# A change to a kernel

A Trainium2 kernel in Tile. Each change is traced through the code before it is run; then its result is given, and at the end why.

## The inputs

From the reference program:

~~~python
D_MODEL = 1024
BATCH = 1
SEQ = 256
DEPTH = 1
D_MIX = D_MODEL
HG_WIDTH = D_MIX // 2
HG_DK = 128
HG_DV = 128
HG_HEADS = HG_WIDTH // HG_DV
HG_CHUNK = 64
NSA_WIDTH = D_MIX - HG_WIDTH
NSA_DH = 64
NSA_HEADS = NSA_WIDTH // NSA_DH
NSA_KV_HEADS = 2
NSA_GROUP = NSA_HEADS // NSA_KV_HEADS
CMP_LEN = 32
CMP_STRIDE = 16
SLC_LEN = 64
SLC_TOPK = 16
WIN = 512
Q_BLOCK = 128
PLE_DIM = 256
PEER_HEADS = 8
PEER_NKEYS = 128
PEER_N = PEER_NKEYS * PEER_NKEYS
PEER_DKEY = 256
PEER_TOPK = 16
PEER_TOKEN_BLOCK = 128
EPS = 1e-6
KV_WIDTH = NSA_KV_HEADS * NSA_DH
SPLIT_SIZES = (HG_WIDTH, HG_WIDTH, HG_WIDTH, HG_WIDTH, NSA_WIDTH,
               KV_WIDTH, KV_WIDTH, KV_WIDTH, KV_WIDTH, KV_WIDTH, KV_WIDTH, 3 * NSA_HEADS)
SPLIT_POINTS = tuple(int(v) for v in np.cumsum(SPLIT_SIZES)[:-1])
D_IN = int(sum(SPLIT_SIZES))
DEPTH_2 = 2
GRID_W = 64
CTX_LEN = 256
N_MIXERS = 4
HEAD_DIM = 64
ROPE_THETA = 10000.0
NA_HEADS = 16
NA_WIN_H = 8
NA_WIN_W = 16
GQA_HEADS = 16
SWA_HEADS = 16
def setup_inputs(seed=0):
    out = dict(first_inputs(seed))
    for name, value in second_inputs(seed + 1).items():
        if name != "x":
            out[name + "_2"] = value
    return out
def setup_inputs(seed=0):
    import zlib
    import numpy as np
    out = dict(_drawn_inputs(seed))
    spreads = {}
    factors = {'hg_lb_logits': 5.987,
     'hg_out_norm': 4.235,
     'nsa_q_norm': 3.884,
     'nsa_k_norm': 4.191,
     'cmp_pe': 2.918,
     'nsa_out_norm': 3.095,
     'ffn_norm': 2.823,
     'ple_gate_norm': 8.0,
     'ada_b_2': 3.045,
     'norm_mix_2': 8.0,
     'norm_ffn_2': 8.0,
     'norm_final_2': 2.718,
     'na_rpb_2': 8.0,
     'gqa_q_gain_2': 8.0,
     'gqa_k_gain_2': 8.0}
    for name, (base, spread) in spreads.items():
        noise = np.random.default_rng([zlib.crc32(name.encode()), seed]).standard_normal(out[name].shape)
        drawn = base * np.exp(spread * noise) if base else spread * noise
        out[name] = __import__('jax').numpy.asarray(drawn.astype(out[name].dtype))
    for name, factor in factors.items():
        out[name] = (out[name] * factor).astype(out[name].dtype)
    return out
~~~

## The kernel

This version passes the check below. Parts that the changes do not touch are left out, as marked.

~~~python
import math
from contextlib import ExitStack, contextmanager
import numpy as np
import concourse.bass as bass
import concourse.tile as tile
from concourse import mybir
from concourse._compat import with_exitstack
import concourse._compat as _compat
def _warn_once_fixed(msg, *args, **kwargs):
    kwargs.pop("level", None)
    pass
_compat.warn_once_per_call_stack = _warn_once_fixed
_compat.log.warn_once_per_call_stack = _warn_once_fixed
try:
    import concourse.bass as _b
    _b.log.warn_once_per_call_stack = _warn_once_fixed
except Exception:
    pass
FT = mybir.dt.float32
FR = mybir.dt.float32r
BF = mybir.dt.bfloat16
I32 = mybir.dt.int32
U32 = mybir.dt.uint32
AF = mybir.ActivationFunctionType
OP = mybir.AluOpType
AX = mybir.AxisListType
PSUM = bass.MemoryType.PSUM
T = 256
D = 1024
KT = 8
EPS = 1e-6
BIG = 1e30
NADA = 32
AEV = 1
EARLY = 110
POOL_U = (32, 64)
NORM_ACT = (1, 4, 6)
TAIL = 3
OUT_N = "n"
OUT_G = "pp"
LATER = 2
DIAG = ()
DGE = "p"
OLO = "p"
DGB = 2
LAG_N = (3, 2)
LAG_G = (2, 3)
PB_N = 4
PROJ = 6
TWICE = "a"
WIDE = 6
SC_N = "va"
SC_G = "va"
PB_G = 4
AHEAD = 2
SUB_Q = ("v", "v")
SUB_KV = ("vp", "pv")
TURN = (3, 5)
ROPE = "vpv"
ROPE_Q = ("vpv", "vpv")
ROPE_Z = "vv"
SUBS = "pvv"
SQRT = "sqrt_and_others"
NA_O = ("pj pj s s".split(), "pt pt po po".split())
GQA_O = ("pj pj".split(), "s s".split())
E1 = 3
# ... lines 67 to 69 left out
C1 = 1
C2 = 2
ADA_BUFS = 4
HID = 2816
FTL = HID // 128
(G_MIX, G_FFN, G_PLE, G_NM0, G_NM1, G_NF0, G_NF1) = range(7)
class K:
    def __init__(self, ctx, tc, d, out, dbg):
        self.ctx, self.tc, self.nc, self.d, self.out, self.dbg = ctx, tc, tc.nc, d, out, dbg
        self.n = 0
        self.subs = [self.nc.gpsimd if c == "p" else self.nc.vector for c in SUBS]
        self.every = 0
        self.ada_keep = 48 - NADA
    def eng(self, c):
        return self.nc.gpsimd if c == "p" else self.nc.vector
    def pool(self, ctx, name, bufs, space=None):
        kw = {} if space is None else {"space": space}
        if space is None:
            kw["reuse_waits"] = "tile"
        return ctx.enter_context(self.tc.tile_pool(name=name, bufs=bufs, **kw))
    def uid(self, s):
        self.n += 1
        return f"{s}_{self.n}"
    def t(self, pool, shape, dt, tag, bufs=None):
        kw = {} if bufs is None else {"bufs": bufs}
        return pool.tile(shape, dt, name=self.uid(tag), tag=tag, **kw)
    @contextmanager
    def priority(self, p):
        p0, self.tc.cur_priority = self.tc.cur_priority, p
        yield
        self.tc.cur_priority = p0
    def dump(self, name, ap, dst=None):
        if name in self.dbg:
            o = self.dbg[name]
            self.nc.sync.dma_start(o if dst is None else dst(o), ap)
    def wload(self, src, shape=None, sub=None):
        nc = self.nc
        n = 1024 if shape is None else int(np.prod(shape))
        raw = self.t(self.wraw, [128, 1024], FT, "wraw")
        view = raw[:, :n]
        if shape is not None:
# ... lines 111 to 118 left out
    def psum(self, ctx, **banks):
        self.banks = banks
        self.pp = self.pool(ctx, self.uid("psum"), 1, PSUM)
        self.turn = dict(rot=0, acc=0)
    def bank(self, tag):
        return self.t(self.pp, [128, 512], FT, tag, self.banks[tag])
    def turns(self, tag, of):
        if tag in self.banks:
            return self.bank(tag)
        self.turn[tag] += 1
        return self.bank(of[self.turn[tag] % 2])
    def rot(self):
        return self.turns("rot", ("s", "pj"))
    def acc(self):
        return self.turns("acc", ("pt", "po"))
    def mm3(self, ps, a, b, first, last):
        mm = self.nc.tensor.matmul
        mm(ps, a[0], b[0], start=first, stop=False)
        mm(ps, a[0], b[1], start=False, stop=False)
        mm(ps, a[1], b[0], start=False, stop=last)
    def stat_cols(self, w, c0, x, N, ps, m=128):
        hi, lo = self.wunit(w, c0)
        self.stat_unit(hi, lo, x, N, ps)
    def wunit(self, w, c0, sub=None):
        return self.wload(w[:, c0:c0 + 128].rearrange("(k p) n -> p k n", p=128), (KT, 128), sub)
    def stat_unit(self, hi, lo, x, N, ps):
        self.stat_units([(hi, lo)], x, 0, N, [ps])
    def stat_units(self, ws, x, c0, N, pss):
        for k in range(KT):
            s = slice(k * 128, k * 128 + 128)
            for (hi, lo), ps in zip(ws, pss):
                self.mm3(ps, (hi[:, s], lo[:, s]), (x[0][:, k, c0:c0 + N], x[1][:, k, c0:c0 + N]), k == 0, k == KT - 1)
# ... lines 151 to 168 left out
        for i, (x, ps) in enumerate(zip(xs, pss)):
# ... lines 170 to 173 left out
    def preload(self, name):
        self.tc.keep_in_program_order(self.nc.scalar.preload_act_table_set(name))
    def rstd(self, src, groups=1, width=D, junk=None, keep=None):
        nc = self.nc
        sq = self.t(self.tmp, [128, 1024], FT, "sq") if junk is None else junk
# ... lines 179 to 192 left out
    def norm_t(self, hs, x, off, gain, shift=None, bank=None):
# ... lines 194 to 200 left out
        for k2 in range(KT // 2):
# ... lines 202 to 207 left out
            for j in range(2):
# ... lines 209 to 215 left out
                else:
                    if k % 8 in NORM_ACT:
                        nc.scalar.activation(p, p, AF.Identity, scale=gain[:, k:k + 1], bias=shift[:, k:k + 1])
                    else:
                        nc.vector.tensor_scalar(p, p, gain[:, k:k + 1], shift[:, k:k + 1], op0=OP.mult, op1=OP.add)
                    nc.scalar.activation(hi, p, AF.Copy)
                    nc.vector.tensor_sub(lo, p, hi.bitcast(FT))
    def bcast_row(self, pool, src, n, tag, bufs=None):
        t = self.t(pool, [128, n], FT, tag, bufs)
        self.nc.sync.dma_start(t[:], bass.AP(tensor=src.tensor, offset=src.offset, ap=[[0, 128], [1, n]]))
        return t
    def mixer(self):
        nc, d, tc = self.nc, self.d, self.tc
        with ExitStack() as ctx:
            self.psum(ctx, rot=4, nsa=3, ada=1)
            cc = self.cc
            self.tc.keep_in_program_order(nc.scalar.activation(cc[:], cc[:], AF.Silu))
            self.preload(SQRT)
            self.tmp = self.pool(ctx, "tmp", 1)
            P = self.pool(ctx, "mix", 1)
            W = self.pool(ctx, "mixw", 1)
# ... lines 237 to 255 left out
                    nc.vector.tensor_tensor(q_[:].rearrange("p (r g w) -> p g r w", r=4, g=2)[:, g],
                                            pss[i][:, g * 256:g * 256 + 256].rearrange("p (r w) -> p r w", r=4),
                                            r[:, g * 4:g * 4 + 4].unsqueeze(2).to_broadcast([128, 4, 64]), op=OP.mult)
                qn.append(q_)
            pss = [self.rot() for _ in range(2)]
            self.move_cols(w, 2560, 512, xs, pss)
            kv1 = []
            for i in range(2):
                t_ = self.t(P, [128, 512], FT, f"kv1{i}")
                nc.scalar.activation(t_[:], pss[i][:], AF.Copy)
                kv1.append(t_)
            pss = [self.rot() for _ in range(2)]
            self.move_cols(w, 3072, 280, xs, pss)
            kv2, gates = [], []
            for i in range(2):
                t_ = self.t(P, [128, 256], FT, f"kv2{i}")
                nc.scalar.activation(t_[:], pss[i][:, :256], AF.Copy)
                kv2.append(t_)
                g_ = self.t(P, [128, 8, 3], FT, f"gate{i}")
                nc.scalar.activation(g_[:].rearrange("p a b -> p (a b)"), pss[i][:, 256:280], AF.Sigmoid)
                gates.append(g_)
            kg = self.t(P, [128, 3], FT, "kg")
            nc.sync.dma_start(kg[:], d["kg"])
            dm = self.t(P, [128, 2, 256], FT, "dm")
            nc.sync.dma_start(dm[:], d["dm"])
            cdm = self.t(P, [128, 2, 2, 128], FT, "cdm")
            nc.sync.dma_start(cdm[:], d["cdm"])
            cw1 = self.t(P, [128, 2, 16, 64], FT, "cw1")
            nc.sync.dma_start(cw1[:], d["cw1"])
            cw2 = self.t(P, [64, 2, 64], FT, "cw2")
            nc.sync.dma_start(cw2[:], d["cw2"])
            cpe = self.t(P, [128, 2, 16], FT, "cpe")
            nc.sync.dma_start(cpe[:], d["cpe"])
            nsn = self.bcast_row(P, d["nsa_out_norm"], 512, "nsn")
            kcg = self.bcast_row(P, d["nsa_k_norm"], 64, "kcg")
            mixed = [self.t(P, [128, D], FT, f"mixed{i}") for i in range(2)]
            self.nsa(P, W, kg, dm, cdm, cw1, cw2, cpe, kcg, nsn, qn, kv1, kv2, gates, mixed)
            hgc = self.t(P, [128, 2, 4], FT, "hgc")
            nc.sync.dma_start(hgc[:], d["hgc"])
            cbm = self.t(P, [128, 128], I32, "cbm")
            nc.sync.dma_start(cbm[:], d["cbm"])
            hgn = self.bcast_row(P, d["hg_out_norm"], 512, "hgn")
            lt = self.t(P, [128, 6, 4], FT, "lt")
            nc.vector.tensor_tensor(lt[:, 0], hgc[:, 0], hgc[:, 1], op=OP.max)
            nc.vector.tensor_sub(lt[:, 1], hgc[:, 0], lt[:, 0])
            nc.vector.tensor_sub(lt[:, 2], hgc[:, 1], lt[:, 0])
            nc.scalar.activation(lt[:, 1:3], lt[:, 1:3], AF.Exp)
            nc.vector.tensor_add(lt[:, 3], lt[:, 1], lt[:, 2])
            nc.vector.reciprocal(lt[:, 3], lt[:, 3])
            nc.vector.tensor_mul(lt[:, 4], lt[:, 1], lt[:, 3])
            nc.vector.tensor_scalar(lt[:, 5], lt[:, 4], -1.0, 1.0, op0=OP.mult, op1=OP.add)
            forget = self.t(P, [128, 4, T], FT, "forget")
            key = self.t(P, [128, 4, T], FT, "key")
            query = self.t(P, [128, 4, T], FT, "query")
            for h in range(4):
                ps = self.rot()
                self.stat_cols(w, 512 + h * 128, x, T, ps[:, :T])
                if h % 2:
                    self.ada_step()
                nc.scalar.activation(forget[:, h], ps[:, :T], AF.Sigmoid)
                nc.vector.tensor_scalar(forget[:, h], forget[:, h], lt[:, 5, h:h + 1], lt[:, 4, h:h + 1],
# ... lines 317 to 320 left out
            for h in range(4):
                ps = self.rot()
                self.stat_cols(w, h * 128, x, T, ps[:, :T])
                if h % 2:
                    self.ada_step()
                nc.scalar.activation(query[:, h], ps[:, :T], AF.Silu)
            nc.vector.tensor_scalar(query[:], query[:], 128 ** -0.5, None, op0=OP.mult)
# ... lines 328 to 330 left out
            for i in range(2):
                t_ = self.t(P, [128, 512], FT, f"vi{i}")
                nc.scalar.activation(t_[:], pss[i][:], AF.Copy)
                vi.append(t_)
            pss = [self.rot() for _ in range(2)]
# ... lines 336 to 341 left out
            self.hgrn(P, W, cbm, forget, key, query, logf, vi, sg, mixed)
            self.ada_step(0)
            mT = (self.t(P, [128, KT, T], FR, "xhi"), self.t(P, [128, KT, T], FR, "xlo"))
            for k2 in range(KT // 2):
                ps = self.rot()
                for j in range(2):
                    for i in range(2):
                        nc.tensor.transpose(ps[:, j * 256 + i * 128:j * 256 + i * 128 + 128],
                                            mixed[i][:, (2 * k2 + j) * 128:(2 * k2 + j + 1) * 128], self.ident[:])
                hi = mT[0][:, 2 * k2:2 * k2 + 2].rearrange("p a b -> p (a b)")
                lo = mT[1][:, 2 * k2:2 * k2 + 2].rearrange("p a b -> p (a b)")
                nc.scalar.activation(hi, ps[:], AF.Copy)
                nc.vector.tensor_sub(lo, ps[:], hi.bitcast(FT))
            xs = [lambda k, i=i: (mT[0][:, k, i * 128:(i + 1) * 128], mT[1][:, k, i * 128:(i + 1) * 128])
# ... lines 356 to 366 left out
    def hgrn(self, P, W, cbm, forget, key, query, logf, vi, sg, mixed):
        nc = self.nc
        G = self.t(P, [128, 4, T], FT, "G")
# ... lines 370 to 407 left out
        S = {}
        S12 = self.t(P, [128, 4, T], FT, "query")
        for c in range(3):
# ... lines 411 to 413 left out
            for h in range(4):
                nc.tensor.matmul(ps[:, h * 128:h * 128 + 128], kin[rows, pr, h], vi[pr][rows, h * 128:h * 128 + 128],
                                 start=True, stop=True)
            S[c + 1] = S12[:, :, c * 128:c * 128 + 128] if c < 2 else self.t(P, [128, 4, 128], FT, "S")[:]
            ps4 = ps[:].rearrange("p (h t) -> p h t", h=4)
# ... lines 419 to 424 left out
        for pr in range(2):
            self.ada_step(H1)
            po = self.rot()
            for h in range(4):
                o = po[:, h * 128:h * 128 + 128]
                nc.tensor.matmul(o, aT[:, pr, h], vi[pr][:, h * 128:h * 128 + 128], start=(h == 0), stop=False,
                                 skip_group_check=True)
                for b in range(2):
                    c = 2 * pr + b
                    if c == 0:
                        continue
                    nc.tensor.matmul(po[b * 64:b * 64 + 64, h * 128:h * 128 + 128],
                                     q_in[:, h, c * 64:c * 64 + 64], S[c][:, h, :], start=False, stop=(h == 3),
                                     skip_group_check=True)
            r = self.rstd(po[:], 4, 128)
            o_ = mixed[pr][:, :512]
# ... lines 441 to 446 left out
    def nsa(self, P, W, kg, dm, cdm, cw1, cw2, cpe, kcg, nsn, qn, kv1, kv2, gates, mixed):
        nc = self.nc
        ident = self.ident
        qT = self.t(P, [128, 4, T], FT, "qT")
        for r2 in range(2):
            ps = self.bank("nsa")
            for j in range(2):
                r = 2 * r2 + j
                for i in range(2):
                    nc.tensor.transpose(ps[:, j * 256 + i * 128:j * 256 + i * 128 + 128],
                                        qn[i][:, r * 128:r * 128 + 128], ident[:])
            nc.vector.tensor_scalar(qT[:, 2 * r2:2 * r2 + 2].rearrange("p a b -> p (a b)"), ps[:],
                                    kg[:, 0:1], 0.125, op0=OP.mult, op1=OP.mult)
        KTl = self.t(P, [128, 2, T], FT, "KTl")
        kraw = self.t(P, [128, 2, 2, 128], FT, "kraw")
        for i in range(2):
            nc.vector.tensor_copy(kraw[:, i, 0], kv1[i][:, 256:384])
            nc.vector.tensor_copy(kraw[:, i, 1], kv2[i][:, 0:128])
        r = self.rstd(kraw[:].rearrange("p a b c -> p (a b c)"), 8, 64)
        k8 = kraw[:].rearrange("p a b (g d) -> p (a b g) d", d=64)
        nc.vector.tensor_tensor(k8, k8, r[:, :8].unsqueeze(2).to_broadcast([128, 8, 64]), op=OP.mult)
        ps = self.bank("nsa")
        for b in range(2):
            for i in range(2):
                nc.tensor.transpose(ps[:, b * 256 + i * 128:b * 256 + i * 128 + 128], kraw[:, i, b], ident[:])
        for b in range(2):
            nc.vector.tensor_scalar(KTl[:, b], ps[:, b * 256:b * 256 + 256], kg[:, 1 + b:2 + b], None, op0=OP.mult)
        ps = self.bank("nsa")
        for kind in range(2):
            for i in range(2):
                nc.tensor.transpose(ps[:, kind * 256 + i * 128:kind * 256 + i * 128 + 128],
                                    kv1[i][:, kind * 128:kind * 128 + 128], ident[:])
        st = self.t(P, [128, 2, 2, 128], FT, "cst")
        for g in range(2):
            for par in range(2):
                src = ps[g * 64:g * 64 + 64].rearrange("p (k t b) -> p k t b", k=2, b=2)[:, :, :, par]
                nc.scalar.activation(st[par * 64:par * 64 + 64, :, g], src, AF.Copy)
        self.ada_step(C1)
        hT = self.t(P, [64, 2, 32], FT, "chT")
        pk = []
        for kind in range(2):
            ph = self.bank("nsa")
            for j in range(16):
                src = st[:, kind, :, j:j + 8 * 14 + 1:8]
                nc.tensor.matmul(ph[:64, :30].rearrange("p (g n) -> p g n", g=2), cw1[:, kind, j], src,
                                 start=(j == 0), stop=(j == 15))
            pp = self.bank("nsa")
            for j in range(16):
                nc.tensor.matmul(pp[:64, :2], cw1[:, kind, j], cpe[:, kind, j:j + 1].to_broadcast([128, 2]),
                                 start=(j == 0), stop=(j == 15))
            pb = self.t(self.small, [128, 32], FT, "st")
            nc.vector.tensor_copy(pb[:64, 0:1], pp[:64, 0:1])
            nc.scalar.activation(hT[:, kind, :30], ph[:64, :30], AF.Gelu_apprx_tanh, bias=pb[:64, 0:1])
            self.ada_step(C2)
        kcT = self.t(P, [128, 16], FT, "kcT")
        vcm = self.t(P, [16, 2, 64], FT, "vcm")
        pc = self.bank("nsa")
        for g in range(2):
            nc.tensor.matmul(pc[:15, g * 64:g * 64 + 64], hT[:, 0, g * 15:g * 15 + 15], cw2[:, 0], start=True, stop=True)
        for g in range(2):
            nc.tensor.matmul(pc[:15, 128 + g * 64:128 + g * 64 + 64], hT[:, 1, g * 15:g * 15 + 15], cw2[:, 1],
                             start=True, stop=True)
        nc.scalar.activation(vcm[:15].rearrange("p g d -> p (g d)"), pc[:15, 128:256], AF.Copy)
        kcn = self.t(P, [16, 2, 64], FT, "kcn")
        sq = self.t(self.tmp, [128, 1024], FT, "sq")
        rr = self.t(self.small, [128, 32], FT, "st")
        nc.scalar.activation(sq[:15, :128], pc[:15, :128], AF.Square)
        nc.vector.reduce_sum(rr[:15, 0:2], sq[:15, :128].rearrange("p (g d) -> p g d", g=2), axis=AX.X)
        nc.vector.tensor_scalar(rr[:15, 2:4], rr[:15, 0:2], 1.0 / 64, EPS, op0=OP.mult, op1=OP.add)
        nc.scalar.activation(rr[:15, 4:6], rr[:15, 2:4], AF.Sqrt)
        nc.vector.reciprocal(rr[:15, 6:8], rr[:15, 4:6])
        nc.vector.tensor_tensor(kcn[:15], pc[:15, :128].rearrange("p (g d) -> p g d", g=2),
                                rr[:15, 6:8].unsqueeze(2).to_broadcast([15, 2, 64]), op=OP.mult)
        nc.vector.tensor_tensor(kcn[:15], kcn[:15], kcg[:15].unsqueeze(1).to_broadcast([15, 2, 64]), op=OP.mult)
        pt = self.bank("nsa")
        nc.tensor.transpose(pt[:, :15], kcn[:15].rearrange("p g d -> p (g d)"), ident[:15, :15])
        nc.vector.tensor_copy(kcT[:, :15], pt[:, :15])
        for i in range(2):
            nk = (i + 1) * 128
            PR = self.t(P, [128, 8, 2, nk], FT, f"PR{i}")
            mx = self.t(P, [128, 8, 2], FT, f"mx{i}")
            sm = self.t(P, [128, 8, 3], FT, f"sm{i}")
            pcs = [self.bank("nsa") for _ in range(2)]
            for r in range(4):
                for g in range(2):
                    nc.tensor.matmul(pcs[g][:, r * 16:r * 16 + 15], qT[g * 64:g * 64 + 64, r, i * 128:i * 128 + 128],
                                     kcT[g * 64:g * 64 + 64, :15], start=True, stop=True)
            sc = self.t(W, [128, 8, 16], FT, "sc")
            nc.vector.memset(sc[:], 0.0)
            c3 = lambda a: a.rearrange("p (h n) -> p h n", h=4)[:, :, :15]
            for g in range(2):
                nc.vector.tensor_tensor(sc[:, g * 4:g * 4 + 4, :15], c3(pcs[g][:, :64]),
                                        c3(cdm[:, i, 0, g * 64:g * 64 + 64]), op=OP.add)
            cm = self.t(self.small, [128, 32], FT, "st")
            nc.vector.tensor_reduce(cm[:, :8], sc[:, :, :15], AX.X, OP.max)
            nc.vector.tensor_tensor(sc[:, :, :15], sc[:, :, :15], cm[:, :8].unsqueeze(2).to_broadcast([128, 8, 15]),
# ... lines 543 to 547 left out
            for h in range(8):
                if h % 4 == 3:
                    self.ada_step(S1)
                g, r = divmod(h, 4)
                ps = self.bank("nsa")
                nc.tensor.matmul(ps[:, :2 * nk].rearrange("p (b k) -> p b k", b=2),
                                 qT[g * 64:g * 64 + 64, r, i * 128:i * 128 + 128],
                                 KTl[g * 64:g * 64 + 64, :, :nk], start=True, stop=True)
                nc.vector.scalar_tensor_tensor(PR[:, h], dm[:, i, :nk].unsqueeze(1).to_broadcast([128, 2, nk]),
                                               -(2.0 ** -(h + 1)), ps[:, :2 * nk].rearrange("p (b k) -> p b k", b=2),
                                               op0=OP.mult, op1=OP.add)
            nc.vector.tensor_reduce(mx[:], PR[:], AX.X, OP.max, negate=True)
            for h in range(8):
                for b in range(2):
                    nc.scalar.activation(PR[:, h, b], PR[:, h, b], AF.Exp, bias=mx[:, h, b:b + 1],
                                         accum_out=sm[:, h, 1 + b:2 + b])
            nc.vector.tensor_scalar(sm[:], sm[:], 1e-30, None, op0=OP.max)
# ... lines 565 to 567 left out
            nc.vector.tensor_tensor(sc[:], sc[:], sca[:, :, 0:1].to_broadcast([128, 8, 16]), op=OP.mult)
            pT = self.bank("nsa")
            for h in range(8):
                if h % 4 == 0:
                    pT = self.bank("nsa")
                    cT = self.t(W, [16, 4, 128], FT, "cT", bufs=2)
                nc.tensor.transpose(pT[:16, (h % 4) * 128:(h % 4) * 128 + 128], sc[:, h], ident[:])
                if h % 4 == 3:
                    nc.scalar.activation(cT[:].rearrange("p a b -> p (a b)"), pT[:16], AF.Copy)
                    if h == 3:
                        cT0 = cT
            cTs = [cT0, cT]
            po = self.bank("nsa")
            for h in range(8):
# ... lines 582 to 591 left out
                PT = self.t(W, [128, 4, 128], FT, "PT", bufs=2)
# ... lines 593 to 607 left out
            self.dump("o_nsa", mixed[i][:, 512:], lambda o: o[i * 128:(i + 1) * 128])
    def top16(self, pool, src, n, vals, idx):
        nc = self.nc
        nc.vector.max(vals[:, 0:8], src)
        nc.vector.max_index(idx[:, 0:8], vals[:, 0:8], src)
        rest = self.t(pool, [128, n], FT, f"rest{n}", bufs=2)
        nc.vector.match_replace(rest[:], vals[:, 0:8], src, -3.0e38)
        nc.vector.max(vals[:, 8:16], rest[:])
        nc.vector.max_index(idx[:, 8:16], vals[:, 8:16], rest[:])
    def peer(self):
        nc, d = self.nc, self.d
        with ExitStack() as ctx:
            P = self.pool(ctx, "peer", 1)
            x = (self.t(P, [128, KT, T], FR, "pxhi"), self.t(P, [128, KT, T], FR, "pxlo"))
            G = [self.t(P, [128, 64, T], FT, "Glo"), None]
            J = self.t(P, [128, 3, T], FT, "J")
# ... lines 624 to 642 left out
            with ExitStack() as cx:
                Q = self.pool(cx, "topk", 1)
# ... lines 645 to 671 left out
                for i in range(2):
# ... lines 673 to 713 left out
                    for c in range(3):
                        nc.tensor.transpose(ps[:, c * 128:c * 128 + 128], w[:, c], self.ident[:])
                    nc.scalar.activation(J[:, :, i * 128:i * 128 + 128], ps[:, :384].rearrange("p (c t) -> p c t", c=3),
                                         AF.Copy)
            P2 = self.pool(ctx, "peer2", 1)
            G[1] = self.t(P2, [128, 64, T], FT, "Ghi")
            ib = iota[:].unsqueeze(1).to_broadcast([128, 4, 128])
            for t0 in range(0, T, 4):
                A = self.t(P, [128, 4, 128], FT, "A", bufs=2)
                B = self.t(P, [128, 4, 128], FT, "B", bufs=2)
# ... lines 724 to 727 left out
                for k in range(4):
                    nc.scalar.activation(B[:, k], B[:, k], AF.Copy, scale=J[:, 2, t0 + k:t0 + k + 1])
                ps = self.acc()
                for k in range(4):
                    nc.tensor.matmul(ps[:, k * 128:k * 128 + 128], A[:, k], B[:, k], start=True, stop=True)
                n = u_done[0]
                pv = ps[:].rearrange("p (t e) -> p t e", t=4)
                for half in range(2):
                    m = min(max(n - 64 * half, 0), 64)
                    gv = G[half][:, :, t0:t0 + 4].rearrange("p e t -> p t e")
                    if m:
                        nc.vector.tensor_tensor(gv[:, :, :m], gv[:, :, :m], pv[:, :, half * 64:half * 64 + m], op=OP.mult)
                    if m < 64:
                        nc.scalar.activation(gv[:, :, m:], pv[:, :, half * 64 + m:half * 64 + 64], AF.Copy)
                tok_done[0] += 4
                u_tile()
# ... lines 744 to 746 left out
            for e in range(128):
                if e == EARLY:
                    self.early = self.tc.cur_priority
                if e % 2 == 0:
                    gh = self.t(P, [128, 2, T], FR, "A", bufs=2)
                    gl = self.t(P, [128, 2, T], FR, "B", bufs=2)
                    g = G[e // 64][:, e % 64:e % 64 + 2]
                    nc.scalar.activation(gh[:], g, AF.Copy)
                    nc.vector.tensor_sub(gl[:], g, gh[:].bitcast(FT))
                hi, lo = self.wload(d["v"][:, e])
                for i in range(2):
                    s = slice(i * 128, i * 128 + 128)
                    for n in range(2):
                        c = slice(n * 512, n * 512 + 512)
                        self.mm3(accs[i][n][:], (gh[:, e % 2, s], gl[:, e % 2, s]), (hi[:, c], lo[:, c]),
                                 e == 0, e == 127)
            for i in range(2):
                for n in range(2):
                    hh = self.h[i][:, n * 512:n * 512 + 512]
                    nc.vector.tensor_add(hh, hh, accs[i][n][:])
        for i in range(2):
            self.dump("h2", self.h[i][:], lambda o: o[i * 128:(i + 1) * 128])
    def ada_steps(self):
        nc, tc = self.nc, self.tc
        for layer in range(2):
            for n in range(3):
                ps = self.bank("ada" if "ada" in self.banks else "po")
                for k in range(KT):
                    pool = self.ada_pool
                    raw = [self.t(pool, [128, 1024], FT, "araw", bufs=ADA_BUFS) for _ in range(2)]
                    for j in range(2):
                        c = n * 2048 + j * 1024
                        nc.gpsimd.dma_start(raw[j][:], self.d["ada_w"][layer, k * 128:(k + 1) * 128, c:c + 1024])
                    for j in range(4):
                        i = nc.tensor.matmul(ps[32 * j:32 * j + 32, :], self.c32[:, k],
                                             raw[j // 2][:, (j % 2) * 512:(j % 2) * 512 + 512],
                                             start=k == 0, stop=k == KT - 1)
                        if j == 0:
                            tc.keep_in_program_order(i)
                    if k == KT - 1:
                        o = self.t(pool, [128, 512], FT, "m4")
                        tc.keep_in_program_order(nc.vector.tensor_copy(o[:], ps[:]))
                        for s in range(2):
                            nc.sync.dma_start(self.md[layer, s, n * 2048:(n + 1) * 2048].rearrange("(a b) -> a b", a=4),
                                              o[s:128:32])
                    yield
    def ada_step(self, n=1):
        for _ in range(n):
            if self.ada_left > self.ada_keep:
                self.ada_left -= 1
                next(self.adas, None)
    def ada(self, P, layer):
        nc, d = self.nc, self.d
        r2 = self.t(P, [48, 2, 128], FT, "r2")
        nc.sync.dma_start(r2[:], self.md[layer].rearrange("s (a b) -> a s b", b=128))
        b = self.t(P, [48, 128], FT, "adab")
        nc.sync.dma_start(b[:], d["ada_b"][layer])
        nc.vector.tensor_tensor(r2[:], r2[:], b[:].unsqueeze(1).to_broadcast([48, 2, 128]), op=OP.add)
        nc.sync.dma_start(self.md2[layer].rearrange("s (a b) -> a s b", b=128), r2[:])
        ps = self.bank("ada" if "ada" in self.banks else "po")
        for s in range(2):
            nc.tensor.transpose(ps[:, s * 48:s * 48 + 48], r2[:, s], self.ident[:48, :48])
        nc.vector.tensor_copy(self.mcol[:, layer].rearrange("p s n -> p (s n)"), ps[:, :96])
        for s in range(2):
            for j, g in enumerate((G_NM0 + layer, G_NF0 + layer)):
                sc = self.mcol[:, layer, s, 8 + 24 * j:16 + 24 * j]
                nc.vector.scalar_tensor_tensor(sc, sc, 1.0, self.gcol[:, g], op0=OP.add, op1=OP.mult)
    def mod(self, layer, stream, j):
        m = self.mcol[:, layer, stream]
        return m[:, 8 + 24 * j:16 + 24 * j], m[:, 24 * j:24 * j + 8]
    def gate_row(self, pool, layer, stream, j, tag):
        return self.bcast_row(pool, self.md2[layer, stream, 2048 + 3072 * j:3072 + 3072 * j], 1024, tag)
    def ple(self):
        nc, d = self.nc, self.d
        with ExitStack() as ctx:
            P = self.pool(ctx, "ple", 1)
            p = self.t(P, [128, 2, T], FT, "p")
            nc.sync.dma_start(p[:], d["pT"])
            px = (self.t(P, [128, 2, T], FR, "phi"), self.t(P, [128, 2, T], FR, "plo"))
            nc.scalar.activation(px[0][:], p[:], AF.Copy)
            nc.vector.tensor_sub(px[1][:], p[:], px[0][:].bitcast(FT))
            self.norm_t(self.h, self.x, 0, self.gcol[:, G_PLE], bank="pt")
            xs = self.rows(self.x, 2)
            pxs = self.rows(px, 2)
            for n in range(2):
                pp = [self.bank("po") for _ in range(2)]
                self.move_cols(d["ple_proj"], n * 512, 512, pxs, pp, kt=2)
                pg = [self.bank("pt") for _ in range(2)]
                self.move_cols(d["ple_gate_w"], n * 512, 512, xs, pg, tail=TAIL * n)
                for i in range(2):
                    s = self.t(P, [128, 512], FT, "sig", bufs=2)
                    nc.scalar.activation(s[:], pg[i][:], AF.Sigmoid)
                    nc.vector.tensor_mul(s[:], s[:], pp[i][:])
                    hh = self.h[i][:, n * 512:n * 512 + 512]
                    nc.vector.tensor_add(hh, hh, s[:])
        for i in range(2):
            self.dump("h3", self.h[i][:], lambda o: o[i * 128:(i + 1) * 128])
    def rows(self, x, n, off=0):
        return [lambda k, i=i: (x[0][:, k, off + i * 128:off + i * 128 + 128],
                                x[1][:, k, off + i * 128:off + i * 128 + 128]) for i in range(n)]
    def residual(self, pool, w, kt, rows, streams, gates, banks, then):
        nc = self.nc
        hs = [h for t, _ in streams for h in t]
        for n in range(2):
            pss = [self.bank(b) for b in banks[n]]
            def done(i):
                y = self.t(pool, [128, 512], FT, "resid", bufs=2)
                nc.vector.tensor_mul(y[:], pss[i][:], gates[i // 2][:, n * 512:n * 512 + 512])
                hh = hs[i][:, n * 512:n * 512 + 512]
                nc.vector.tensor_add(hh, hh, y[:])
                if n and i % 2:
                    then(*streams[i // 2])
            self.move_cols(w, n * 512, 512, rows, pss, kt=kt, tail=TAIL * n, preload=SQRT if n else None, done=done)
    def norm_mod(self, layer, j):
        return lambda hs, s: self.norm_t(hs, self.x, 256 * s, *self.mod(layer, s, j), bank=None if s else "acc")
    def ffn_start(self, layer):
        w_in = self.d["ffn_w_in"][layer]
        self.ws = [self.wunit(w_in, c, sub) for c, sub in zip((0, HID, 128), self.subs)]
        self.wps = [self.rot() for _ in self.ws]
    def ffn_first(self, s):
        c = slice(256 * s, 256 * s + 256)
        self.stat_units(self.ws, self.x, 256 * s, 256, [ps[:, c] for ps in self.wps])
    def ffn(self, layer, streams, then):
        nc, d = self.nc, self.d
        N = 256 * len(streams)
        w_in, w_out = d["ffn_w_in"][layer], d["ffn_w_out"][layer]
        x = self.x
        with ExitStack() as ctx:
            P = self.pool(ctx, f"ffnh{layer}", 1)
            H = (self.t(P, [128, FTL, N], FR, "Hhi"), self.t(P, [128, FTL, N], FR, "Hlo"))
# ... lines 877 to 894 left out
    def split(self, hi, lo, ps, scale=None):
        nc = self.nc
        if scale is None:
            nc.scalar.activation(hi, ps, AF.Copy)
            nc.vector.tensor_sub(lo, ps, hi.bitcast(FT))
        else:
            nc.scalar.activation(hi, ps, AF.Copy, scale=scale)
            nc.vector.scalar_tensor_tensor(lo, ps, scale, hi.bitcast(FT), op0=OP.mult, op1=OP.subtract)
    def split_later(self, pool, hi, lo, ps, rows, how):
        nc = self.nc
        if how == "n":
            return self.split(hi, lo, ps)
        y = self.t(pool, [128, T], FT, "later", bufs=LATER)
        nc.scalar.activation(y[rows], ps, AF.Copy)
        if how == "pp":
            nc.gpsimd.tensor_copy(hi, y[rows])
        else:
            nc.scalar.activation(hi, y[rows], AF.Copy)
        nc.gpsimd.tensor_sub(lo, y[rows], hi.bitcast(FT))
    def stack(self, x, ps, scale=None):
        nc = self.nc
        for b in range(2):
            r, o = slice(64 * b, 64 * b + 64), slice(64 - 64 * b, 128 - 64 * b)
            if scale is None:
                nc.scalar.activation(x[b][r], ps[r], AF.Copy)
                nc.vector.tensor_sub(x[b][o], ps[r], x[b][r].bitcast(FT))
            else:
                nc.scalar.activation(x[b][r], ps[r], AF.Copy, scale=scale)
                nc.vector.scalar_tensor_tensor(x[b][o], ps[r], scale, x[b][r].bitcast(FT),
                                               op0=OP.mult, op1=OP.subtract)
    def twice(self, x, lo, ps):
        nc = self.nc
        for b in range(2):
            r, o = slice(64 * b, 64 * b + 64), slice(64 - 64 * b, 128 - 64 * b)
            nc.scalar.activation(x[b][r], ps[r], AF.Copy)
            if TWICE == "p":
                nc.gpsimd.tensor_copy(x[b][o], x[b][r])
            elif TWICE == "a":
                nc.scalar.activation(x[b][o], ps[r], AF.Copy)
            else:
                nc.sync.dma_start(x[b][o], x[b][r])
            nc.vector.tensor_sub(lo[r], ps[r], x[b][r].bitcast(FT))
    def heads(self, pool, group, q, k, v, out, nk, first, last, bias=None, wide=False, scale=SC_N, pb=PB_N, ones=None, lag=LAG_N):
        nc = self.nc
        nkt = nk // 128
# ... lines 940 to 961 left out
        def turn(i):
            s = slice(i * 128, i * 128 + 128)
            p = p_[i]
            if not PT:
                PT.extend(self.t(pool, [128, 4, T], FR, tag, bufs=2) for tag in ("PTh", "PTl"))
            pt = self.bank("pt")
            for kt in range(nkt):
                nc.tensor.transpose(pt[:, kt * 128:kt * 128 + 128], p[:, kt * 128:kt * 128 + 128], self.ident[:])
            v3 = pt[:, :nk].rearrange("p (k q) -> p k q", k=nkt)
            self.split(PT[0][:, :nkt, s], PT[1][:, :nkt, s], v3)
# ... lines 972 to 986 left out
    def interleave(self, heads, others):
        todo = [(at, -1, j, f) for j, (at, f) in enumerate(others)]
        todo += [(2 * n + at, n, j, f) for n, parts in enumerate(heads) for j, (at, f) in enumerate(parts)]
        for _, _, _, f in sorted(todo, key=lambda x: x[:3]):
            f()
    def na(self):
# ... lines 993 to 995 left out
        with ExitStack() as ctx:
            P = self.pool(ctx, "na", 1)
            oT = (self.t(P, [128, KT, 512], FR, "oThi"), self.t(P, [128, KT, 512], FR, "oTlo"))
            with ExitStack() as cx:
                X = self.pool(cx, "nax", 1)
                V = (self.t(X, [128, 4, D], FR, "Vhi"), self.t(X, [128, 4, D], FR, "Vlo"))
                def values(s, n, bank):
                    pss = [self.bank(bank) for _ in range(2)]
                    self.move_cols(w, 2048 + n * 512, 512, self.rows(x, 2, 256 * s), pss)
                    c = slice(n * 512, n * 512 + 512)
                    for i in range(2):
                        self.split(V[0][:, 2 * s + i, c], V[1][:, 2 * s + i, c], pss[i][:])
# ... lines 1008 to 1015 left out
                A = self.pool(cx, "naa", 1)
                parts, group = {}, []
                def project(p):
                    Q = [self.t(A, [128, 512], FR, f"Q{b}", bufs=2) for b in range(2)]
# ... lines 1020 to 1036 left out
                    def done(po):
                        self.split_later(A, oT[0][r, p, j], oT[1][r, p, j], po[:64, :T], r, OUT_N)
# ... lines 1039 to 1045 left out
            R = self.pool(ctx, "nar", 1)
# ... lines 1047 to 1049 left out
            def then(hs, s):
                if s == 0:
                    self.ffn_start(0)
                    self.ffn_first(1)
                norm(hs, s)
# ... lines 1055 to 1059 left out
        def then(hs, s):
            if s == 0:
                self.kv = self.gqa_kv(1, "pj")
            norm(hs, s)
# ... lines 1064 to 1067 left out
    def gqa_kv(self, s, bank):
        pss = [self.bank(bank) for _ in range(2)]
        self.move_cols(self.d["gqa_w_qkv"], 1024, 512, self.rows(self.x, 2, 256 * s), pss, subs=SUB_KV[s])
        return pss
    def gqa(self):
        nc, d = self.nc, self.d
        w = d["gqa_w_qkv"]
        with ExitStack() as ctx:
            P = self.pool(ctx, "gqa", 1)
            oT = (self.t(P, [128, KT, T], FR, "oThi"), self.t(P, [128, KT, T], FR, "oTlo"))
            x = self.x
            with ExitStack() as cx:
# ... lines 1080 to 1082 left out
                A = self.pool(cx, "gqaa", 1)
# ... lines 1084 to 1091 left out
                def rotate(y, out, n, j, i, on=ROPE):
                    t2 = self.t(A, [128, 512], FT, "rt", bufs=2)
                    self.eng(on[0]).tensor_tensor(t2[:, :n * 64].rearrange("p (h w) -> p h w", h=n), y,
                                            tab[:, j, i, 0].unsqueeze(1).to_broadcast([128, n, 64]), op=OP.mult)
                    t3 = self.t(A, [128, 512], FT, "rt2", bufs=2)
                    y5 = y.rearrange("p h (a b c) -> p h a b c", a=2, b=2)
                    o5 = t3[:, :n * 64].rearrange("p (h a b c) -> p h a b c", h=n, a=2, b=2)
                    s4 = tab[:, j, i, 1].rearrange("p (a b c) -> p a b c", a=2, b=2)
                    for b in range(2):
                        self.eng(on[1 + b]).tensor_tensor(o5[:, :, :, b], y5[:, :, :, 1 - b],
                                                s4[:, :, b].unsqueeze(1).to_broadcast([128, n, 2, 16]), op=OP.mult)
                    return t2, t3
                KTt = [self.t(A, [128, 2, 512], FR, f"KT{g}") for g in range(2)]
                KTl = self.t(A, [128, 2, 512], FR, "KTl")
                V = (self.t(A, [128, 4, 256], FR, "Vhi"), self.t(A, [128, 4, 256], FR, "Vlo"))
# ... lines 1107 to 1127 left out
                Q = [self.t(A, [128, 2, 4, T], FR, f"Q{g}") for g in range(2)]
                def queries(m, bank):
                    pss = [self.bank(bank) for _ in range(2)]
                    self.move_cols(w, m * 512, 512, self.rows(x, 2), pss, subs=SUB_Q[m])
                    return pss
                def turned(m, i, src, r):
                    y = self.t(A, [128, 512], FT, "qy", bufs=2)
                    y3 = y[:].rearrange("p (h w) -> p h w", h=8)
# ... lines 1136 to 1155 left out
                    def done(po):
                        if h not in DIAG:
                            self.split_later(A, oT[0][ro, h // 2], oT[1][ro, h // 2], po[:64, :T], ro, OUT_G)
                            return
                        y = self.t(A, [128, T], FT, f"kn{h // 2 % 4}")
                        nc.scalar.activation(y[ro], po[:64, T:], AF.Copy)
                        nc.vector.tensor_mul(y[ro], y[ro], po[:64, :T])
                        nc.scalar.activation(oT[0][ro, h // 2], y[ro], AF.Copy)
                        self.eng(OLO).tensor_sub(oT[1][ro, h // 2], y[ro], oT[0][ro, h // 2].bitcast(FT))
# ... lines 1165 to 1174 left out
                def project():
                    later["q"] = queries(1, "pj")
                    later["r"] = [self.rstd(ps[:], 8, 64, keep=self.t(A, [128, 32], FT, f"r{i}"))
                                  for i, ps in enumerate(later["q"])]
# ... lines 1179 to 1181 left out
            R = self.pool(ctx, "gqar", 1)
# ... lines 1183 to 1185 left out
            def then(hs, s):
                self.ffn_start(1)
                norm(hs, s)
# ... lines 1189 to 1192 left out
        with ExitStack() as ctx:
            P = self.pool(ctx, "fin", 1)
# ... lines 1195 to 1200 left out
    def setup(self):
# ... lines 1202 to 1211 left out
        for i in range(2):
            h = self.t(self.consts, [128, D], FT, f"h{i}")
            nc.sync.dma_start(h[:], d["x"][i * 128:(i + 1) * 128])
            self.h.append(h)
        self.ident = self.t(self.consts, [128, 128], FT, "ident")
        nc.sync.dma_start(self.ident[:], d["ident"])
        dram = self.pool(ctx, "dram", 1, bass.MemoryType.DRAM)
        self.md = self.t(dram, [2, 2, 6 * D], FT, "md")
# ... lines 1220 to 1223 left out
    def run(self, stage=99):
# ... lines 1225 to 1229 left out
        if stage >= 3:
            P = self.pool(self.ctx, "main", 1)
            self.x = (self.t(P, [128, KT, 512], FR, "xhi"), self.t(P, [128, KT, 512], FR, "xlo"))
            self.tmp = self.ntmp = self.pool(self.ctx, "ntmp", 1)
            P = self.pool(self.ctx, "hcp", 1)
            self.hc = []
            for i in range(2):
                h = self.t(P, [128, D], FT, f"hc{i}")
                self.nc.gpsimd.dma_start(h[:], self.d["ctx"][i * 128:(i + 1) * 128])
                self.hc.append(h)
            self.na()
            self.gqa()
def layouts(inp):
    a = {k: np.asarray(v) for k, v in inp.items()}
    f = np.float32
    C = np.ascontiguousarray
    o = {}
    o["x"] = a["x"][0]
    o["w_in"] = a["w_in"][0]
    o["w_out"] = a["w_out"][0]
    o["ident"] = np.eye(128, dtype=f)
    col = lambda v: v.reshape(8, 128).T
    o["gcol"] = C(np.stack([col(a["mix_norm"][0]), col(a["ffn_norm"][0]), col(a["ple_gate_norm"][0]),
                            col(a["norm_mix_2"][0]), col(a["norm_mix_2"][1]),
                            col(a["norm_ffn_2"][0]), col(a["norm_ffn_2"][1])], 1))
    o["hgc"] = C(a["hg_lb_logits"].reshape(2, 4, 128).transpose(2, 0, 1))
    kn = a["nsa_k_norm"][0]
    dup = lambda v: np.concatenate([v, v])
    o["kg"] = C(np.stack([dup(a["nsa_q_norm"][0]), dup(kn[1]), dup(kn[2])], 1))
    o["nsa_k_norm"] = kn[0]
    o["hg_out_norm"] = a["hg_out_norm"][0]
    o["nsa_out_norm"] = a["nsa_out_norm"][0]
    s, t = np.arange(128)[:, None], np.arange(128)[None, :]
    o["cbm"] = ((s // 64 == t // 64) & (s <= t)).astype(np.int32)
    dm = np.zeros((128, 2, 256), f)
    cdm = np.zeros((128, 2, 2, 8, 16), f)
    p = np.arange(128)
    slopes = 2.0 ** -np.arange(1, 9)
    for i in range(2):
        dist = (i * 128 + p)[:, None] - np.arange(256)[None]
        dm[:, i] = np.where(dist >= 0, dist, BIG)
        dc = (i * 128 + p)[:, None] - (np.arange(15) * 16 + 31)[None]
        cdm[:, i, 0, :, :15] = np.where(dc[:, None] >= 0, -slopes[None, :, None] * dc[:, None], -BIG)
        cdm[:, i, 1, :, :15] = (dc[:, None] >= 0)
    o["dm"], o["cdm"] = dm, cdm.reshape(128, 2, 2, 128)
    o["cw1"] = C(a["cmp_w1"][0].reshape(2, 16, 128, 64).transpose(2, 0, 1, 3))
    o["cw2"] = C(a["cmp_w2"][0].transpose(1, 0, 2))
    o["wq"] = a["peer_wq"][0]
    o["keysT"] = C(a["peer_keys"][0].reshape(16, 128, 128).transpose(2, 0, 1))
    o["uT"] = C(a["peer_u"][0].reshape(128, 128, 8, 128).transpose(1, 3, 2, 0)).reshape(128, 128, 1024)
    o["v"] = a["peer_v"][0].reshape(128, 128, 1024)
    o["iota"] = np.broadcast_to(np.arange(128, dtype=f), (128, 128)).copy()
    o["pT"] = C(a["p"][0, 0].T.reshape(2, 128, T).transpose(1, 0, 2))
    o["ple_proj"], o["ple_gate_w"] = a["ple_proj"][0], a["ple_gate_w"][0]
    o["ctx"] = a["ctx_2"][0]
    o["cc"] = C(np.stack([a["c_2"][0], a["c_ctx_2"]], 1).reshape(8, 128, 2).transpose(1, 0, 2))
    o["ada_w"] = a["ada_w_2"]
    o["ada_b"] = a["ada_b_2"].reshape(2, 48, 128)
    o["ffn_w_in"], o["ffn_w_out"] = a["ffn_w_in_2"], a["ffn_w_out_2"]
    o["na_w_qkv"], o["na_w_o"] = a["na_w_qkv_2"][0], a["na_w_o_2"][0]
    o["gqa_w_qkv"], o["gqa_w_o"] = a["gqa_w_qkv_2"][0], a["gqa_w_o_2"][0]
    o["norm_final"] = a["norm_final_2"]
    qr, qc = np.arange(256)[:, None] // 64, np.arange(256)[:, None] % 64
    kr, kc = np.arange(256)[None] // 64, np.arange(256)[None] % 64
    start = np.clip(qc - 8, 0, 48)
    inside = (kc >= start) & (kc < start + 16)
    pad = np.concatenate([a["na_rpb_2"][0].reshape(16, -1), np.full((16, 1), -BIG, f)], 1)
    at = np.where(inside, (kr - qr + 7) * 31 + np.clip(kc - qc + 15, 0, 30), 15 * 31)
    o["na_bias"] = C(pad[:, at].reshape(8, 2, 2, 128, 256).transpose(0, 3, 1, 2, 4))
    half = 32
    inv = (f(1.0) / (f(10000.0) ** (np.arange(0, half, 2, dtype=f) / f(half)))).astype(f)
    tt = np.arange(T)
    rope = np.zeros((T, 2, 2, 2, 16), f)
    for x, pos in enumerate((tt // 64, tt % 64)):
        ang = pos.astype(f)[:, None] * inv
        for y in range(2):
            rope[:, 0, x, y] = np.cos(ang)
            rope[:, 1, x, y] = np.sin(ang) * (-1 if y == 0 else 1)
    o["rope"] = C(rope.reshape(2, 128, 2, 64).transpose(1, 0, 2, 3))
    sw = lambda v: C(v.reshape(2, 2, 16)[:, ::-1]).reshape(64)
    gq, gk = a["gqa_q_gain_2"][0], a["gqa_k_gain_2"][0]
    o["gqa_gain"] = np.stack([gq, sw(gq), gk, sw(gk)])
    o["cpe"] = C(a["cmp_pe"][0].reshape(2, 16, 128).transpose(2, 0, 1))
    return o
@with_exitstack
def build(ctx, tc, d, out, dbg=None, stage=99):
    K(ctx, tc, d, out, dbg or {}).run(stage)
def kernel(**inputs):
# ... lines 1318 to 1321 left out
    for name, a in layouts(inputs).items():
        a = np.ascontiguousarray(a)
        arrays[f"in_{name}"] = a
        args[name] = nc.dram_tensor(f"in_{name}", a.shape, mybir.dt.from_np(a.dtype), kind="ExternalInput").ap()
    out = nc.dram_tensor("out_0_dram", (1, T, D), FT, kind="ExternalOutput").ap()
# ... lines 1327 to 1331 left out
~~~

## The check

Each version is built for the chip and then run in the instruction-level simulator with its race detector on. The run must end, and the outputs must be finite and agree with the reference within bounds. A version can fail by a data race, a semaphore race, a deadlock, NaN or inf, wrong values, a read of memory that it has not written, or a refusal by the build. The simulator fills memory that was never written with NaN and refuses most reads of bytes that still belong to an earlier tile. Tile gives a tile its slot at its first write; tiles of one tag take their slots in the order in which the code first writes them, while other ready work may be reordered; a deadlock over slots is found when the kernel is built.

## Change 1, to the kernel above

~~~diff
--- before.py
+++ after.py
@@ -36,6 +36,7 @@
 POOL_U = (32, 64)
 NORM_ACT = (1, 4, 6)
 TAIL = 3
+GATE = 2
 OUT_N = "n"
 OUT_G = "pp"
 LATER = 2
@@ -280,9 +281,9 @@
             nc.sync.dma_start(dm[:], d["dm"])
             cdm = self.t(P, [128, 2, 2, 128], FT, "cdm")
             nc.sync.dma_start(cdm[:], d["cdm"])
-            cw1 = self.t(P, [128, 2, 16, 64], FT, "cw1")
+            cw1 = self.t(P, [128, 16, 128], FT, "cw1")
             nc.sync.dma_start(cw1[:], d["cw1"])
-            cw2 = self.t(P, [64, 2, 64], FT, "cw2")
+            cw2 = self.t(P, [128, 64], FT, "cw2")
             nc.sync.dma_start(cw2[:], d["cw2"])
             cpe = self.t(P, [128, 2, 16], FT, "cpe")
             nc.sync.dma_start(cpe[:], d["cpe"])
@@ -482,30 +483,31 @@
                 src = ps[g * 64:g * 64 + 64].rearrange("p (k t b) -> p k t b", k=2, b=2)[:, :, :, par]
                 nc.scalar.activation(st[par * 64:par * 64 + 64, :, g], src, AF.Copy)
         self.ada_step(C1)
-        hT = self.t(P, [64, 2, 32], FT, "chT")
-        pk = []
+        hT = self.t(P, [128, 32], FT, "chT")
+        ph = self.bank("nsa")
+        for j in range(16):
+            nc.tensor.matmul(ph[:, :60].rearrange("p (k n) -> p k n", n=15), cw1[:, j],
+                             st[:, :, :, j:j + 8 * 14 + 1:8].rearrange("p k g n -> p (k g) n"),
+                             start=(j == 0), stop=(j == 15))
+        self.ada_step(C2)
+        pp = self.bank("nsa")
+        for j in range(16):
+            nc.tensor.matmul(pp[:, :2], cw1[:, j], cpe[:, :, j], start=(j == 0), stop=(j == 15))
         for kind in range(2):
-            ph = self.bank("nsa")
-            for j in range(16):
-                src = st[:, kind, :, j:j + 8 * 14 + 1:8]
-                nc.tensor.matmul(ph[:64, :30].rearrange("p (g n) -> p g n", g=2), cw1[:, kind, j], src,
-                                 start=(j == 0), stop=(j == 15))
-            pp = self.bank("nsa")
-            for j in range(16):
-                nc.tensor.matmul(pp[:64, :2], cw1[:, kind, j], cpe[:, kind, j:j + 1].to_broadcast([128, 2]),
-                                 start=(j == 0), stop=(j == 15))
+            rows = slice(64 * kind, 64 * kind + 64)
             pb = self.t(self.small, [128, 32], FT, "st")
-            nc.vector.tensor_copy(pb[:64, 0:1], pp[:64, 0:1])
-            nc.scalar.activation(hT[:, kind, :30], ph[:64, :30], AF.Gelu_apprx_tanh, bias=pb[:64, 0:1])
-            self.ada_step(C2)
+            nc.vector.tensor_copy(pb[rows, 0:1], pp[rows, kind:kind + 1])
+            nc.scalar.activation(hT[rows, :30], ph[rows, 30 * kind:30 * kind + 30], AF.Gelu_apprx_tanh,
+                                 bias=pb[rows, 0:1])
+        self.ada_step(C2)
         kcT = self.t(P, [128, 16], FT, "kcT")
         vcm = self.t(P, [16, 2, 64], FT, "vcm")
         pc = self.bank("nsa")
-        for g in range(2):
-            nc.tensor.matmul(pc[:15, g * 64:g * 64 + 64], hT[:, 0, g * 15:g * 15 + 15], cw2[:, 0], start=True, stop=True)
-        for g in range(2):
-            nc.tensor.matmul(pc[:15, 128 + g * 64:128 + g * 64 + 64], hT[:, 1, g * 15:g * 15 + 15], cw2[:, 1],
-                             start=True, stop=True)
+        for kind in range(2):
+            rows = slice(64 * kind, 64 * kind + 64)
+            for g in range(2):
+                c = 128 * kind + 64 * g
+                nc.tensor.matmul(pc[:15, c:c + 64], hT[rows, g * 15:g * 15 + 15], cw2[rows], start=True, stop=True)
         nc.scalar.activation(vcm[:15].rearrange("p g d -> p (g d)"), pc[:15, 128:256], AF.Copy)
         kcn = self.t(P, [16, 2, 64], FT, "kcn")
         sq = self.t(self.tmp, [128, 1024], FT, "sq")
@@ -774,6 +776,8 @@
                 for k in range(KT):
                     pool = self.ada_pool
                     raw = [self.t(pool, [128, 1024], FT, "araw", bufs=ADA_BUFS) for _ in range(2)]
+                    if layer == n == k == 0 and GATE >= 0:
+                        nc.gpsimd.tensor_copy(raw[0][:, :1], self.h[GATE][:, :1] if GATE < 2 else self.ident[:, :1])
                     for j in range(2):
                         c = n * 2048 + j * 1024
                         nc.gpsimd.dma_start(raw[j][:], self.d["ada_w"][layer, k * 128:(k + 1) * 128, c:c + 1024])
@@ -1272,8 +1276,8 @@
         cdm[:, i, 0, :, :15] = np.where(dc[:, None] >= 0, -slopes[None, :, None] * dc[:, None], -BIG)
         cdm[:, i, 1, :, :15] = (dc[:, None] >= 0)
     o["dm"], o["cdm"] = dm, cdm.reshape(128, 2, 2, 128)
-    o["cw1"] = C(a["cmp_w1"][0].reshape(2, 16, 128, 64).transpose(2, 0, 1, 3))
-    o["cw2"] = C(a["cmp_w2"][0].transpose(1, 0, 2))
+    o["cw1"] = C(a["cmp_w1"][0].reshape(2, 16, 128, 64).transpose(2, 1, 0, 3)).reshape(128, 16, 128)
+    o["cw2"] = a["cmp_w2"][0].reshape(128, 64)
     o["wq"] = a["peer_wq"][0]
     o["keysT"] = C(a["peer_keys"][0].reshape(16, 128, 128).transpose(2, 0, 1))
     o["uT"] = C(a["peer_u"][0].reshape(128, 128, 8, 128).transpose(1, 3, 2, 0)).reshape(128, 128, 1024)
~~~

### Trace

1. The diff, hunk by hunk.
- Constants: adds `GATE = 2`.
- `mixer` loads: `cw1` becomes [128, 16, 128] (was [128, 2, 16, 64]), `cw2` becomes [128, 64] (was [64, 2, 64]); pool `P`, same tags.
- `nsa`, first layer: `hT` becomes [128, 32]; one `ph` group over `ph[:, :60]` and one `pp` group over `pp[:, :2]`, both tag "nsa" (3 banks); per `kind`, `pb[rows]` (tag "st") and `hT[rows, :30]`; `ada_step(C2)` calls moved.
- `nsa`, second layer: four matmuls into `pc[:15, c:c + 64]` from `hT[rows]` and `cw2[rows]`.
- `ada_steps`: one GpSimd copy into `raw[0][:, :1]` (tag "araw") before its first DMA.
- `layouts`: new host layouts of `cw1` and `cw2`.

2. Host layouts. `cmp_w1[0].reshape(2, 16, 128, 64).transpose(2, 1, 0, 3)` is [p, j, kind, c], reshaped to (128, 16, 128): column `kind*64 + c` of `cw1[:, j]` holds the old `cw1[p, kind, j, c]`. The old `cw2` was `transpose(1, 0, 2)` of a [2, 64, 64] array; the new reshape puts kind 0 on partitions 0-63 and kind 1 on 64-127. Tile shapes and DRAM shapes agree. `cw1` is 8 KiB per partition as before; `cw2` drops from 512 to 256 bytes and `hT` from 256 to 128.

3. The `ph` group. `st` is [128, 2, 2, 128], all of it written by the four `nc.scalar.activation(st[par * 64:par * 64 + 64, :, g], src, AF.Copy)`. The slice `j:j + 113:8` gives j=0: 0, 8, ..., 112; j=7: 7, ..., 119; j=15: 15, ..., 127. That is 15 elements and in bounds each time. Can `(k g)` merge? The strides are k 256 and g 128 with g count 2, so 256 = 2·128 and it merges into 4 steps of 128. The output is `ph[:, :60]` as [128, 4, 15], with M = 128 from `cw1[:, j]`. Column `(2k + g)*15 + n` holds data of kind k, row `64*kind + c` weights of kind `kind`. The matched blocks are rows 0-63 × columns 0-29 and rows 64-127 × columns 30-59, and `ph[rows, 30 * kind:30 * kind + 30]` reads exactly these. `start=(j == 0)` opens one group in the bank.

4. The `pp` group. `cpe[:, :, j]` is [128, 2] with step 16. Column k is `cw1[:, j].T @ cpe[:, k, j]`, summed over 16 trips. `pp[rows, kind:kind + 1]` takes rows 0-63 of column 0 and rows 64-127 of column 1, the matched pairs. `pb[rows, 0:1]` is written before the activation reads it as bias, on the same partitions as the input and the output. `hT[0:64, :30]` and `hT[64:128, :30]` are both written; the later reads stop at column 29, so columns 30-31 stay unread.

5. Slots of "nsa". The order is `ps` (transposes of `kv1`), `ph`, `pp`, `pc`, `pt`. With 3 banks, `pc` needs the bank of `ps`, whose readers are the `st` copies that `ph` already depends on. `pt` needs the bank of `ph` or of `pp`, freed by the two Gelu activations (which depend only on `ph` and `pb`) or by the two `pb` copies (which depend only on `pp`). Neither wait points back at its waiter. Two "st" tiles of `self.small` are taken in turn as before; the pool's `bufs` is left out. Even at one buffer the second `pb` waits only for the first activation. The removed block carried no explicit waits.

6. `ada_step(C2)`. It was called twice (once per kind) and is called twice now, so `ada_left` ends at the same count. The steps issue matmuls into the "ada" bank, apart from "nsa". One now falls between the `ph` and `pp` groups, in the "ada" bank and not in theirs, so no written-bits of theirs are disturbed.

7. The `pc` matmuls, by hand.
- kind 0, g 0: c=0, `hT[0:64, 0:15]`, `cw2[0:64]`, columns 0-63.
- kind 0, g 1: c=64, `hT[0:64, 15:30]`, columns 64-127.
- kind 1, g 0: c=128, `hT[64:128, 0:15]`, `cw2[64:128]`, columns 128-191.
- kind 1, g 1: c=192, `hT[64:128, 15:30]`, columns 192-255.

The values match the old loops. Each has `start=True, stop=True`, so nothing accumulates and cleared bits do no harm.

8. Row tiles in `pc`. Do the four matmuls share a PE row tile? The Trainium skill, "TensorE: Matmul & The Clock Gate", takes the row position from the partition where `lhsT` and `rhs` start, and says small-K matmuls in distinct row groups run concurrently. Before the change `hT` and `cw2` were 64-partition tiles starting at 0, so all four used row tile 0. Now matmuls 1-2 start at partition 0 and matmuls 3-4 at partition 64, each with K = 64. All four write the one tile `pc = self.bank("nsa")`, partitions 0-14: one bank, quadrant 0.

9. What orders matmul 2 against matmul 3? The Trainium skill, "PSUM — Partial Sum Buffer", says different row tiles cannot access the same bank at once, that software must synchronise them, and that two such writes into one bank × quadrant raised the collision error at four or more columns per matmul; disjoint columns do not help. Here each writes 64 columns. Matmuls start and complete in program order, which still lets the two overlap in time. Tile gives two TensorE instructions queue order only. Matmul 3 waits on the second Gelu activation (writer of `hT[64:128]`) and on the `cw2` DMA; neither depends on matmuls 1-2. No instruction between them reads `pc`: the first reader, `nc.scalar.activation(vcm[:15]..., pc[:15, 128:256], AF.Copy)`, follows all four. The printed code elsewhere separates this case: `pcs = [self.bank("nsa") for _ in range(2)]` gives each of `qT[g * 64:g * 64 + 64]` its own bank. The `hgrn` writes into one `ps` share `rows` across `h`. In `pc` two row tiles write one bank with no semaphore edge between them, which is a PSUM bank conflict.

10. The gate copy. With `GATE = 2` the condition `layer == n == k == 0 and GATE >= 0` holds once, and `GATE < 2` is false, so the source is `self.ident[:, :1]`. Both operands are fp32 SBUF, legal for GpSimd. `self.ident` is loaded in `setup` by `nc.sync.dma_start(self.ident[:], d["ident"])`; the generator body first runs at an `ada_step` call, and the printed ones lie in `mixer` and later. The lines creating `self.adas` are left out. The next GpSimd instruction, `dma_start(raw[0][:], ...)`, overwrites all 1024 columns of the same tile; Tile tracks that write-after-write, so column 0 ends with the weight. `raw[0]` still has its first write ahead of `raw[1]`, and `ident` depends on no "araw" slot, so the copy delays the load and nothing more.

11. Weighing. Layouts, indices, first writes, slots and the gate copy close. The one open fault is steps 8-9: `nc.tensor.matmul(pc[:15, c:c + 64], hT[rows, ...], cw2[rows], ...)` writes one bank from row tiles 0 and 64 with queue order only. The missing edge is in the program whatever the timing, so the race detector should report it at the third `pc` matmul, before any output is compared. A refusal at build for the same pair is the lesser alternative. The forecast is a data race in PSUM.

Verdict before the run: it fails with a data race (chance of passing: 14 in 100).

### Result

The version failed with a data race.

~~~text
PsumBankConflict: PSUM bank conflict (core 0): PE WRITE(nsa_135_598) and the earlier PE WRITE(nsa_135_598) both use PSUM bank 5, partitions 0-31, and nothing orders them: the earlier instruction is PE instruction #314 and engine PE is only synchronized with PE instructions through #294. PSUM collision: two Tensor Engine matmuls from different row tiles (stationary operands at SBUF partitions 0 and 64, tiling mode 64x32) write the same PSUM bank quadrant (partitions 0-14 and 0-14) without ordering. The PE array runs different row tiles of one tiling mode concurrently; on trn2 this is NRT error 1004 (PSUM_COLLISION) at 4 or more fp32 columns per matmul and silently wrong sums at 1-2 columns.
Prior Instruction I-600 :  PE Matmult out=[dt.float32@nsa_135_598_set+64:[[512, 15], [1, 64]]] in=[dt.float32@cw2_98_454_set:[[64, 64], [1, 64]], dt.float32@chT_119_519_set+15:[[32, 64], [1, 15]]] start_tensor_calc=True stop_tensor_calc=True tile_size=(64, 32) tile_position=(0, 0) 
Current Instruction I-601 :  PE Matmult wait:S[Activation_49]>=51 out=[dt.float32@nsa_135_598_set+128:[[512, 15], [1, 64]]] in=[dt.float32@cw2_98_454_set+4096:[[64, 64], [1, 64]], dt.float32@chT_119_519_set+2048:[[32, 64], [1, 15]]] start_tensor_calc=True stop_tensor_calc=True tile_size=(64, 32) tile_position=(64, 0) 
~~~

## Trying a fix

Steps 8 and 9 found it: `nsa_135_598` is `pc`; I-600 is kind 0, g 1 at `tile_position=(0, 0)`, I-601 is kind 1, g 0 at `(64, 0)`. A separate "nsa" tile per `kind` supplies what is missing; no other printed place needs it.

~~~diff
--- before.py
+++ after.py
@@ -503,11 +503,12 @@
         kcT = self.t(P, [128, 16], FT, "kcT")
         vcm = self.t(P, [16, 2, 64], FT, "vcm")
-        pc = self.bank("nsa")
+        pc, pv = [self.bank("nsa") for _ in range(2)]
         for kind in range(2):
             rows = slice(64 * kind, 64 * kind + 64)
             for g in range(2):
-                c = 128 * kind + 64 * g
-                nc.tensor.matmul(pc[:15, c:c + 64], hT[rows, g * 15:g * 15 + 15], cw2[rows], start=True, stop=True)
-        nc.scalar.activation(vcm[:15].rearrange("p g d -> p (g d)"), pc[:15, 128:256], AF.Copy)
+                c = 64 * g
+                nc.tensor.matmul((pc, pv)[kind][:15, c:c + 64], hT[rows, g * 15:g * 15 + 15], cw2[rows],
+                                 start=True, stop=True)
+        nc.scalar.activation(vcm[:15].rearrange("p g d -> p (g d)"), pv[:15, :128], AF.Copy)
         kcn = self.t(P, [16, 2, 64], FT, "kcn")
         sq = self.t(self.tmp, [128, 1024], FT, "sq")
~~~

Row tile 0 now writes only `pc` and row tile 64 only `pv`, two live tiles in two banks. The `pc` readers keep columns 0-127. With three "nsa" banks, `pc`, `pv` and `pt` wait for the readers of `ps`, `ph` and `pp`, none of which waits on them, so no slot deadlock arises. A later fault that this one hid, perhaps around the gate copy, is the remaining risk and looks small. Chance of passing: 90 in 100.

The patched version passed the check.

The patched version passed, which confirms the shared bank as the fault and shows no later one; it was not run on a chip. The patch cures the fault: the two row tiles now write separate tiles, with no wait added between them. It keeps all of the change and gives up one bank of slack in the three "nsa" banks.

## Why change 1 failed

The rule that decides the case comes from the Trainium skill, "PSUM — Partial Sum Buffer": writes from different row tiles of one tiling mode into one bank × quadrant need synchronisation, and queue order gives none. Before the change `hT` and `cw2` both started at partition 0, so all four matmuls used one row tile, where queue order suffices. A chip is exposed too: at 64 columns per matmul the same page reports error 1004 when such writes overlap (not run for this kernel).

The trace in hindsight. Steps 8 and 9 decided it and hold. The result settles the doubt in step 11: the build accepted the kernel, and the race detector reported the third `pc` matmul. The patched version touches only the `pc` lines, so it keeps the layouts, the `ph` and `pp` groups and the gate copy of steps 2-4 and 10, and these passed the check with it, though no run tested one alone. The slot order of step 5 gains one tile, `pv`, and still builds. Step 10 rested partly on left-out lines (creation of `self.adas`), and step 9's remark on `rows` in `hgrn` rested on an unprinted definition.

To carry over. When a change moves matmul operands onto different start partitions (stacking K = 64 blocks at partitions 0 and 64), check every PSUM tile they write: matmuls of one tiling mode from different row tiles that would write the same bank × quadrant need separate banks, or a wait or an explicit drain between them, even on disjoint columns.
